# A change to a kernel

A Trainium2 kernel in raw Bass. Each change is traced through the code before it is run; then its result is given, and at the end why.

## The inputs

From the reference program:

~~~python
D_MODEL = 1024
BATCH = 1
SEQ = 512
DEPTH = 1
DEC_BATCH = 8
DEC_SEQ = 8
PAST_LEN = 2048
PAGE_SIZE = 128
HEAD_DIM = 64
MIX_WIDTH = D_MODEL
A_WIDTH = MIX_WIDTH // 2
B_WIDTH = MIX_WIDTH - A_WIDTH
A_HEADS = A_WIDTH // HEAD_DIM
B_HEADS = B_WIDTH // (2 * HEAD_DIM)
B_VDIM = 2 * HEAD_DIM
DILATIONS = ((128, 1), (512, 4), (2048, 16))
WINDOW_MAX = 2048
BAND_BLOCK = 128
D_FF = ((8 * D_MODEL // 3 + 127) // 128) * 128
ROPE_THETA = 10000.0
LN_EPS = 1e-5
RMS_EPS = 1e-5
DEEPNORM_ALPHA = (2.0 * DEPTH) ** 0.25
DEEPNORM_BETA = (8.0 * DEPTH) ** -0.25
FFN_RES = 0.5
N_ADA = 9
QKV_SPLITS = (A_WIDTH, 2 * A_WIDTH, 3 * A_WIDTH,
              3 * A_WIDTH + 2 * B_HEADS * HEAD_DIM,
              3 * A_WIDTH + 4 * B_HEADS * HEAD_DIM)
QKV_WIDTH = 3 * A_WIDTH + 4 * B_HEADS * HEAD_DIM + B_HEADS * B_VDIM
kernel_name = "hybrid_dilated_diff_attn_decoder_step"
_drawn_inputs = setup_inputs
def setup_inputs(seed: int = 0) -> dict:
    key = jax.random.key(seed)
    ks = jax.random.split(key, 24)
    f32 = jnp.float32
    n_pages = PAST_LEN // PAGE_SIZE
    n_pool = (DEC_BATCH * n_pages * 5) // 4
    w_buf = min(WINDOW_MAX, PAST_LEN)
    def nrm(k, shape, scale=1.0):
        return jax.random.normal(k, shape, f32) * scale
    perm = jax.random.permutation(ks[8], n_pool)
    page_table = perm[: DEC_BATCH * n_pages].reshape(DEC_BATCH, n_pages).astype(jnp.int32)
    return {
        "x_prompt": nrm(ks[0], (BATCH, SEQ, D_MODEL)),
        "x_sample": nrm(ks[1], (DEC_BATCH, DEC_SEQ, D_MODEL)),
        "c_prompt": nrm(ks[2], (BATCH, D_MODEL)),
        "c_sample": nrm(ks[3], (DEC_BATCH, D_MODEL)),
        "cache_win_k": nrm(ks[4], (DEPTH, DEC_BATCH, w_buf, A_HEADS, HEAD_DIM)),
        "cache_win_v": nrm(ks[5], (DEPTH, DEC_BATCH, w_buf, A_HEADS, HEAD_DIM)),
        "cache_diff_k": nrm(ks[6], (DEPTH, n_pool, PAGE_SIZE, B_HEADS, 2, HEAD_DIM)),
        "cache_diff_v": nrm(ks[7], (DEPTH, n_pool, PAGE_SIZE, B_HEADS, B_VDIM)),
        "page_table": page_table,
        "ln_g": 1.0 + nrm(ks[9], (DEPTH, 3, D_MODEL), 0.02),
        "ln_b": nrm(ks[10], (DEPTH, 3, D_MODEL), 0.02),
        "w_ada": nrm(ks[11], (DEPTH, D_MODEL, N_ADA * D_MODEL), D_MODEL ** -0.5),
        "b_ada": nrm(ks[12], (DEPTH, N_ADA * D_MODEL), 0.02),
        "ffn1_w_in": nrm(ks[13], (DEPTH, D_MODEL, 2 * D_FF), D_MODEL ** -0.5),
        "ffn1_w_out": nrm(ks[14], (DEPTH, D_FF, D_MODEL), DEEPNORM_BETA * D_FF ** -0.5),
        "ffn2_w_in": nrm(ks[15], (DEPTH, D_MODEL, 2 * D_FF), D_MODEL ** -0.5),
        "ffn2_w_out": nrm(ks[16], (DEPTH, D_FF, D_MODEL), DEEPNORM_BETA * D_FF ** -0.5),
        "w_qkv": nrm(ks[17], (DEPTH, D_MODEL, QKV_WIDTH), D_MODEL ** -0.5),
        "w_o": nrm(ks[18], (DEPTH, MIX_WIDTH, D_MODEL), DEEPNORM_BETA * MIX_WIDTH ** -0.5),
        "diff_lambda": nrm(ks[19], (DEPTH, 4, HEAD_DIM), 0.1),
        "subln_g": 1.0 + nrm(ks[20], (DEPTH, B_VDIM), 0.02),
    }
def setup_inputs(seed=0):
    import zlib
    import numpy as np
    out = dict(_drawn_inputs(seed))
    spreads = {}
    factors = {'diff_lambda': 3.619, 'subln_g': 29.619, 'cache_win_k': 3.828, 'cache_win_v': 3.541}
    for name, (base, spread) in spreads.items():
        noise = np.random.default_rng([zlib.crc32(name.encode()), seed]).standard_normal(out[name].shape)
        drawn = base * np.exp(spread * noise) if base else spread * noise
        out[name] = __import__('jax').numpy.asarray(drawn.astype(out[name].dtype))
    for name, factor in factors.items():
        out[name] = (out[name] * factor).astype(out[name].dtype)
    return out
~~~

## The kernel

This version passes the check below. Parts that the changes do not touch are left out, as marked.

~~~python
import math
from contextlib import ExitStack
import concourse.bass as bass
import numpy as np
from concourse import mybir
F32 = mybir.dt.float32
F32R = mybir.dt.float32r
I32 = mybir.dt.int32
ALU = mybir.AluOpType
ACT = mybir.ActivationFunctionType
AX_X = mybir.AxisListType.X
ds = bass.ds
P = 128
D = 1024
DB = D // P
NPR = 512
PT_ = NPR // P
NB = 8
NS = 8
NSM = NB * NS
T = NPR + NSM
# ... lines 22 to 26 left out
NC_ = 1 + NB
# ... lines 28 to 30 left out
QW = 512
E = 64
# ... lines 33 to 39 left out
SCALE = E ** -0.5
MASKED = -1e30
WCH = HB * P
# ... lines 43 to 50 left out
A_CHUNKS = (3, 3, 2, 2)
B_CHUNKS = (4, 4, 4, 4)
KV_TILES = A_TILES + NPAGE
RING = KV_TILES // 2
NEWW = 2 * NSM - NS
TILES = PT_ + 1
HALF = D // 2
GATES = (2, 5, 8)
PART = {0: 0, 1: 1, 3: 2, 4: 3, 6: 4, 7: 5}
MIX = 4
def constants():
    inv = (np.float32(10000.0) ** (-np.arange(0, E, 2, dtype=np.float32) / np.float32(E))).astype(np.float32)
    pos = np.concatenate([np.arange(NPR), np.tile(PAST + np.arange(NS), NB)]).astype(np.float32)
    ang = pos[:, None] * inv[None, :]
    rope = np.zeros((P, PT_ + 1, 2, E // 2), np.float32)
# ... lines 66 to 91 left out
def build(nc, x_prompt, x_sample, c_prompt, c_sample, win_k, win_v, diff_k, diff_v, page_table, ln_g, ln_b,
# ... lines 93 to 95 left out
    with ExitStack() as ctx:
        sems = {}
        def sem(name):
            if name not in sems:
                sems[name] = ctx.enter_context(nc.semaphore(name))
            return sems[name]
        at = [nc.sbuf_base + (-nc.sbuf_base) % 64]
        def place(name, shape, dt=F32, offset=None):
            size = int(np.prod(shape[1:])) * 4
            where = at[0] if offset is None else offset
            if offset is None:
                at[0] += (size + 63) // 64 * 64
            assert where + size <= nc.sbuf_usable_end, name
            return nc.alloc_sbuf_tensor_at(name, shape, dt, offset=where), where + (size + 63) // 64 * 64
        ident, _ = place("ident", [P, P])
        one_v, _ = place("one_v", [P, P])
        modT, _ = place("modT", [P, len(PART), DB, NC_])
        colT, _ = place("colT", [P, 128])
        stat, _ = place("stat", [P, 64])
        fuse, _ = place("fuse", [P, DB, NC_])
        sel, _ = place("sel", [P, 4, P])
        pages, _ = place("pages", [1, NB * NPAGE], I32)
        xreg = at[0]
        x_tok, _ = place("x_tok", [P, TILES, D])
        xT, _ = place("xT", [P, DB, T], offset=xreg)
# ... lines 121 to 125 left out
        wlo, treg = place("wlo", [P, 2, WCH], F32R)
        tmp, _ = place("tmp", [P, 4, T])
        hreg = at[0]
        hhi, _ = place("hhi", [P, DB, T], F32R)
        hlo, hend = place("hlo", [P, DB, T], F32R)
        mix_pair, _ = place("mix_pair", [P, DB, 2 * NSM], F32R, offset=treg + 2 * T * 4)
        gate_low, _ = place("gate_low", [P, 2, HALF], offset=treg)
        gate_high, _ = place("gate_high", [P, 2, HALF], offset=treg + 2 * T * 4)
        norm, o = place("norm", [P, TILES, 16], offset=treg - 960)
        assert o <= treg
# ... lines 136 to 146 left out
        assert o <= slots
        wada = [place(f"wada{n}", [P, DB // 2, D], offset=slots + (n + 2) % 4 * AHALF)[0] for n in range(4)]
        ctok, o = place("ctok", [NC_, D], offset=hreg)
        csil, o = place("csil", [NC_, D], offset=o)
        rows, o = place("rows", [P, P], offset=o)
        lamb, o = place("lamb", [P, 4, E], offset=o)
        lamp, o = place("lamp", [P, 2, E], offset=o)
        assert o <= hend
        QT, o = place("QT", [P, 8, T], offset=freg)
        KT, o = place("KT", [P, 8, T], offset=o)
        V, o = place("V", [P, 2, PT_ + 1, QW], offset=o)
        PTo = o
        rot, o = place("rot", [P, PT_ + 1, QW], offset=o)
        rab, o = place("rab", [P, 2, QW], offset=o)
        PTd, o3 = place("PTd", [P, NPAGE + 1, P], offset=PTo)
# ... lines 162 to 177 stand in the diff
        PTp0, o = place("PTp0", [P, PT_, NPR], offset=wreg[0])
        VH0, o = place("VH0", [P, PT_, P], offset=o)
        PP, o = place("PP", [P, 4, NPR], offset=o)
        QP, o = place("QP", [P, 2, 2, P], offset=o)
# ... lines 182 to 185 left out
        assert o <= treg
        f2, o = place("f2", [P, HB, 2 * T], F32R, offset=freg)
        gate_mix0, _ = place("gate_mix0", [P, 2, HALF], offset=freg + 8 * T * 4)
        hf, _ = place("hf", [P, DB, T], offset=o - DB * T * 4)
        quarters3, _ = place("quarters3", [P, 3, 4, TH], offset=o)
        quarter1, _ = place("quarter1", [P, 4, TH], offset=freg + 2 * (HB - 2) * T * 4)
        sumhi, o = place("sumhi", [P, 3, 4, TH], F32R, offset=o)
        sums, _ = place("sums", [P, 3, 4, TH], offset=o)
# ... lines 194 to 196 left out
        for n in range(3):
            w32_c.append(place(f"w32_c{n}", [P, 2 * QW], offset=oc)[0])
            wlo_c.append(place(f"wlo_c{n}", [P, 2 * QW], F32R, offset=oc)[0])
            whi_c.append(place(f"whi_c{n}", [P, 2 * QW], F32R, offset=oc + 2 * QW * 4)[0])
            oc += 4 * QW * 4
# ... lines 202 to 217 left out
        gate_mix1, _ = place("gate_mix1", [P, 2, HALF], offset=rings + 11 * 512)
        turned_h, _ = place("turned_h", [P, 2, 4, P], offset=rings + 11 * 512)
        lnrow = []
        for l, (a, b) in enumerate(((rings + 11 * 512, rings + 19 * 512), (treg + 2 * T * 4, treg), (sreg, sreg + D * 4))):
# ... lines 222 to 227 left out
        assert o <= treg
        first_raw, _ = place("first_raw", [P, 4, P], offset=freg + (2 * HB - 2) * T * 4)
        first_lo, o = place("first_lo", [P, 4, P], F32R, offset=freg + (2 * HB - 2) * T * 4)
        first_hi, o = place("first_hi", [P, 4, P], F32R, offset=o)
        assert o <= freg + 2 * HB * T * 4
        ps = ctx.enter_context(nc.psum_tensor("ps", [P, 8, 512], F32))
        block = ctx.enter_context(nc.Block())
        def pairs(eng, n, body, tail=0, head=1):
# ... lines 236 to 242 left out
        STANDARD = 9
        class Weights:
            def __init__(self, name, chunks, width, base=0):
                self.chunks, self.width, self.base = chunks, width, base
                self.landed = [sem(f"{name}_landed{slot}") for slot in range(2)]
                self.hi, self.lo, self.used = sem(name + "_hi"), sem(name + "_lo"), sem(name + "_used")
        in1 = Weights("w_in", 2 * STANDARD, DB * P)
        qkv = Weights("w_qkv", 24, 2 * QW, 3)
        def load_chunk(ph, c, slot, src, nk):
            if not (isinstance(c, int) and c < 2):
                nc.sync.wait_ge(ph.lo, ph.base + c - 1)
            dst = w32[:, slot, 0:ph.width].rearrange("p (k n) -> p k n", k=nk)
            nc.sync.dma_start(dst, src).then_inc(ph.landed[slot], 16)
        def split_hi(ph, c, slot):
            n = c // 2 * 16 if isinstance(c, int) else (c - slot) * 8
            nc.scalar.wait_ge(ph.landed[slot], n + 16)
            if not (isinstance(c, int) and c < 2):
                nc.scalar.wait_ge(ph.used, ph.base + c - 1)
            w = ph.width
            nc.scalar.activation(whi[:, slot, 0:w], w32[:, slot, 0:w], ACT.Copy).then_inc(ph.hi, 1)
# ... lines 263 to 275 left out
        def chunk_products(ph, slot, nk, xhi, xlo, k0, kall, banks, middle=None):
# ... lines 277 to 288 left out
            m.then_inc(ph.used, 1)
# ... lines 290 to 298 left out
        def first_half(half):
            ds_ = slice(4 * half, 4 * half + 4)
            return ds_, tmp[:, 2, half * 4 * NSM:(half + 1) * 4 * NSM].rearrange("p (d s) -> p d s", s=NSM)
        def first_scalar():
# ... lines 303 to 307 left out
            def lower(d):
                eng.wait_ge(sem("step_rest"), d + 1)
                eng.activation(hlo[:, d, 0:NPR], tmp[:, d % 2, 0:NPR], ACT.Identity, bias=modT[:, 0, d, 0:1],
                               scale=1.0).then_inc(sem("step_hlo"), 1)
            for half in range(2):
# ... lines 313 to 326 left out
                eng.activation(hhi[:, ds_, NPR:T], hs, ACT.Copy).then_inc(sem("step_shi"), 1)
# ... lines 328 to 394 left out
        def first_sums_scalar(f):
            eng = nc.scalar
            for i in (1, 2, 3):
                eng.wait_ge(sem("t_sum"), 4 * f + max(i, 3 if f == 0 and i == 2 else i))
                eng.activation(sumhi[:, i - 1], sums[:, i - 1], ACT.Copy).then_inc(sem("t_hi"), 1)
        def fourth_hi(f):
            eng = nc.scalar
            if f == 0:
                eng.wait_ge(in1.used, 2 * STANDARD)
# ... lines 404 to 406 left out
            eng.activation(hhi[:, 0:4, TH:T], fourth_sum(f), ACT.Copy).then_inc(sem("t_hi"), 1)
# ... lines 408 to 432 left out
        gates_d = nc.dram_tensor("gates", [len(GATES), NSM + 1, D], F32, kind="Internal").ap()
# ... lines 434 to 438 left out
        def gate_stores():
            eng = nc.sync
            eng.wait_ge(sem("grow"), len(GATES))
            for n in range(len(GATES)):
                for j in range(4):
                    cols = slice(256 * j, 256 * (j + 1))
                    eng.dma_start(gates_d[n, NSM:NSM + 1, cols], brow[n][32 * j:32 * j + 1, :]).then_inc(sem("gate_rows"), 16)
                    dst = gates_d[n, 0:NSM, cols].rearrange("(b s) n -> b s n", s=NS)
# ... lines 447 to 480 left out
        def ln_rows(l):
            for row, src in zip(lnrow[l], (ln_g, ln_b)):
                nc.sync.dma_start(row[:], src[:, l, :].to_broadcast([P, D])).then_inc(sem("rows_landed"), 16)
# ... lines 484 to 655 left out
        def tile_upper(l, t):
            eng = nc.scalar
            for b in range(2):
                eng.wait_ge(sem("n_mod"), PT_ * DB * l + DB * t + 4 * b + 4)
                eng.activation(hhi[:, 4 * b:4 * b + 4, t * P:(t + 1) * P], tile_h(l, t, b), ACT.Copy).then_inc(sem("n_hi"), 1)
# ... lines 661 to 680 left out
        def sample_upper(l):
            eng = nc.scalar
            eng.wait_ge(sem("n_smod"), 2 * l + 2)
            eng.activation(sample_parts(l)[0], sample_h(l), ACT.Copy).then_inc(sem("n_hi"), 1)
# ... lines 685 to 728 left out
        def apart_upper():
            eng = nc.scalar
            eng.wait_ge(sem("apart_landed"), 48)
            for n in range(3):
                eng.activation(whi_c[n][:], w32_c[n][:], ACT.Copy).then_inc(qkv.hi, 1)
        def apart_lower(n):
            eng = nc.vector
            eng.wait_ge(qkv.hi, n + 1)
            eng.tensor_tensor(wlo_c[n][:], w32_c[n][:], whi_c[n][:].bitcast(F32), ALU.subtract).then_inc(qkv.lo, 1)
# ... lines 738 to 765 left out
        def standard_first():
            pe = nc.tensor
            for half in range(2):
# ... lines 769 to 781 left out
                for k in range(4 * half, 4 * half + 4):
                    for gu in range(2):
                        m = block_products(in1, gu, k, hhi, hlo, k, DB, 2 * gu, 1)
                        if k == DB - 1:
                            m.then_inc(in1.used, 1)
# ... lines 787 to 804 left out
        def standard_scalar(j):
            eng = nc.scalar
            last = j == STANDARD - 1
# ... lines 808 to 816 left out
            eng.wait_ge(in1.used, 2 * j + 1)
# ... lines 818 to 825 left out
        def standard_vector(j):
            eng = nc.vector
            last = j == STANDARD - 1
# ... lines 829 to 832 left out
            eng.wait_ge(in1.used, 2 * j + 2)
# ... lines 834 to 897 left out
        def ring_loads(f, w_in, w_out):
# ... lines 899 to 902 left out
            for g, (ffn, kind, n) in enumerate(GROUPS):
# ... lines 904 to 910 left out
                if g == first + 1:
                    if f == 0:
                        gate_stores()
                        eng.wait_ge(in1.used, 2 * STANDARD)
# ... lines 915 to 917 left out
                for i in operands(g) if kind == "out" else (A11, S1, A12, A22):
# ... lines 919 to 924 left out
                    dst = ring_raw[g % 2][i][:]
                    if kind == "out":
                        p, h, q = n // 4, n // 2 % 2, n % 2
                        k = p * HB + 7 * q + operands(g).index(i)
                        src = wo_[:, k, h * HALF:(h + 1) * HALF]
                        dst = dst.rearrange("p a n -> p (a n)")
                    else:
                        k0, c0 = (4 if i in (A12, A22) else 0), (FF if i in (S1, A22) else 0) + n * P
                        src = wi[:, k0:k0 + 4, c0:c0 + P]
                    eng.dma_start(dst, src).then_inc(landed_sem(g, i), 16)
# ... lines 935 to 949 left out
        def ring_sums(g):
# ... lines 951 to 953 left out
            def free(i):
# ... lines 955 to 971 left out
        def ring_hi_part(g, i):
# ... lines 973 to 980 left out
            eng.activation(hi_of(g, i)[:], raw_of(g, i)[:], ACT.Copy).then_inc(sem("g_hi"), 1)
# ... lines 982 to 1070 left out
        def copy_first(f, u):
# ... lines 1072 to 1078 left out
            eng.activation(s[:, TH:T], ps[:, unit_banks(u)[0], 0:TH], ACT.Copy).then_inc(sem("u_act"), 1)
# ... lines 1080 to 1092 left out
        def unit_hi(f, u):
# ... lines 1094 to 1096 left out
            eng.activation(f2[:, u % HB, 0:T], s, ACT.Copy).then_inc(sem("u_act"), 1)
# ... lines 1098 to 1271 left out
        def first_load(i, half):
            n = 2 * half + i
            wa = w_ada.rearrange("l (k p) n -> p (l k) n", p=P)
            dst = wada[n][:].rearrange("p a n -> p (a n)").rearrange("p (k n) -> p k n", k=DB)
            src = wa[:, :, i * D + half * (D // 2):i * D + (half + 1) * (D // 2)]
            nc.sync.dma_start(dst, src).then_inc(sem(f"ada_landed{n}"), 16)
# ... lines 1278 to 1288 left out
        def first_row(i, half):
# ... lines 1290 to 1294 left out
            eng.activation(modrow[:, i * P:(i + 1) * P], ps[:, 4 + i, half * P:(half + 1) * P],
                           ACT.Copy).then_inc(sem("mod_row"), 1)
# ... lines 1297 to 1301 left out
        def first_vector(i, half):
# ... lines 1303 to 1305 left out
            src = ps[:, 6 + i, half * P:(half + 1) * P].rearrange("p (j c) -> p j c", j=4)[:, :, 0:NC_]
            dst = modT[:, i, 4 * half:4 * half + 4, :]
            b = colT[:, i * DB + 4 * half:i * DB + 4 * half + 4].unsqueeze(2).to_broadcast([P, 4, NC_])
            eng.tensor_tensor(dst, src, b, ALU.add).then_inc(sem("mod_bias"), 1)
            eng.wait_ge(sem("mod_bias"), n + 1)
            eng.tensor_scalar(dst, dst, float(i), 1.0, ALU.add, ALU.mult).then_inc(sem("mods"), 1)
# ... lines 1312 to 1330 left out
        def ada_row(i):
# ... lines 1332 to 1336 left out
            eng.activation(modrow[:], ps[:, 4 + i % 2, 0:256], ACT.Copy).then_inc(sem("mod_row"), 1)
# ... lines 1338 to 1344 left out
        def ada_vector(i):
# ... lines 1346 to 1353 left out
            src = ps[:, 6 + i % 2, 0:256].rearrange("p (h j c) -> p j h c", h=2, j=4)[:, :, :, 0:NC_]
            dst = modT[:, PART[i], :, :].rearrange("p (j h) c -> p j h c", h=2)
            b = colT[:, i * DB:(i + 1) * DB].rearrange("p (j h) -> p j h", h=2).unsqueeze(3).to_broadcast([P, 4, 2, NC_])
            eng.tensor_tensor(dst, src, b, ALU.add).then_inc(sem("mod_bias"), 1)
# ... lines 1358 to 1360 left out
        def start_sync():
# ... lines 1362 to 1369 left out
            eng.dma_start(lamb[:].rearrange("p a b -> p (a b)"),
                          diff_lambda.rearrange("l a e -> l (a e)").to_broadcast([P, 4 * E])).then_inc(sem("pages"), 16)
# ... lines 1372 to 1411 left out
        def start_scalar():
# ... lines 1413 to 1417 left out
            eng.activation(cT[:, :, 0:NC_], ps[:, 0, 0:DB * 16].rearrange("p (k c) -> p k c", c=16)[:, :, 0:NC_],
                           ACT.Copy).then_inc(sem("cT"), 1)
            eng.wait_ge(sem("lam"), 2)
            eng.activation(stat[:, 0:2], stat[:, 0:2], ACT.Exp).then_inc(sem("lam_exp"), 1)
            for k in range(DB):
                eng.wait_ge(sem("x_turned"), k + 1)
                eng.activation(xT[:, k, 0:NPR], ps[:, k % 3, :], ACT.Copy).then_inc(sem("x_copied"), 1)
# ... lines 1425 to 1442 left out
        ROTS = (0, 1, 3, 4)
        VS = (2, 5)
# ... lines 1445 to 1451 left out
        def qkv_weights(n):
# ... lines 1453 to 1455 left out
            return whi[:, slot, 0:2 * QW], wlo[:, slot, 0:2 * QW]
        def wait_weights(eng, n):
            eng.wait_ge(qkv.lo, n + 1)
        def qkv_sync(load):
# ... lines 1460 to 1467 left out
            def store(g):
                op, os_ = (flat(a) for a in outs[g])
                for t in range(PT_ + 1):
# ... lines 1471 to 1475 left out
                    src = rot[0:n, t, :] if g in ROTS else V[0:n, VS.index(g), t, :]
                    dst = op[t * P:(t + 1) * P, :] if t < PT_ else os_
                    eng.dma_start(dst, src).then_inc(sem(f"kept{g}"), 16)
            eng.wait_ge(sem("g_used"), count_before(group_of(0, "out", 4)))
            for n in range(APART):
                eng.dma_start(w32_c[n][:].rearrange("p (k n) -> p k n", k=2),
                              w[:, 2 * n:2 * n + 2, 0:QW]).then_inc(sem("apart_landed"), 16)
            eng.wait_ge(sem("g_used"), count_before(group_of(1, "in", 0)))
            for g in range(6):
                for c in range(4):
                    if 4 * g + c >= APART:
                        m = qkv_number(4 * g + c)
                        load_chunk(qkv, m, m % 2, w[:, 2 * c:2 * c + 2, g * QW:(g + 1) * QW], 2)
                if g == 0:
                    eng.wait_ge(sem("n_lo"), 9)
                    ln_rows(0)
                    eng.dma_start(ropet[:].rearrange("p a b c -> p (a b c)"), rope_d).then_inc(sem("tables"), 16)
                    eng.dma_start(mask_a[:], mask_a_d).then_inc(sem("tables"), 16)
                    eng.dma_start(past_a[:], past_a_d).then_inc(sem("tables"), 16)
                if g == 5:
                    eng.wait_ge(sem("x_aff"), 2 * TILES)
                    load(0, 0, 0)
# ... lines 1498 to 1505 stand in the diff
            eng.wait_ge(sem("qkv_read"), 4 * (PT_ + 1))
# ... lines 1507 to 1518 stand in the diff
        def wait_value(eng, g, t):
            if t < PT_:
                eng.wait_ge(sem("vout"), VS.index(g) * PT_ + t + 1)
# ... lines 1522 to 1533 left out
        def tile_summed(eng, g, t):
            if t < PT_:
                eng.wait_ge(sem("qkv_sum"), PT_ * g + t + 1)
            else:
                eng.wait_ge(qkv.used, 4 * g + 4)
        TURNS = ((), (0, 1), (2, 3), ())
        def sample_products(g, c):
            m = None
            for k in range(2):
                for n, w in enumerate(qkv_weights(4 * g + c)):
                    m = nc.tensor.matmul(ps[:, qkv_bank(g, PT_), :], pair[:, 2 * c + k, :], w[:, k * QW:(k + 1) * QW],
                                         start=(c == 0 and k == 0 and n == 0), stop=(c == 3 and k == 1 and n == 1))
            return m
        def prompt_products(g, c, t):
            m = None
            whi_n, wlo_n = qkv_weights(4 * g + c)
            for k in range(2):
                kk = 2 * c + k
                wh, wl = whi_n[:, k * QW:(k + 1) * QW], wlo_n[:, k * QW:(k + 1) * QW]
# ... lines 1553 to 1556 left out
        def first_projections():
# ... lines 1558 to 1574 left out
            for c in range(APART):
                sample_products(0, c).then_inc(qkv.used, 1)
        def qkv_tensor():
            pe = nc.tensor
            first_projections()
            for g in range(6):
                for c in range(4):
                    if 4 * g + c >= APART:
# ... lines 1583 to 1598 left out
                        m.then_inc(qkv.used, 1)
# ... lines 1600 to 1602 left out
        def qkv_scalar():
            eng = nc.scalar
            def copy_turned(g, t):
# ... lines 1606 to 1608 left out
                dst = (QT if g in (0, 3) else KT)[:, 4 * (g // 3):4 * (g // 3) + 4, t * P:t * P + n]
                src = ps[:, 6 + r % 2, :].rearrange("p (f t) -> p f t", f=4)[:, :, 0:n]
                eng.activation(dst, src, ACT.Copy, scale=(SCALE if g in (0, 3) else 1.0)).then_inc(sem("qk_copied"), 1)
            def copy_v(g, t):
                tile_summed(eng, g, t)
                eng.activation(V[:, VS.index(g), t, :], ps[:, qkv_bank(g, t), :], ACT.Copy).then_inc(sem("vout"), 1)
            for g in range(6):
                for c in range(4):
                    if 4 * g + c >= APART:
                        m = qkv_number(4 * g + c)
                        split_hi(qkv, m, m % 2)
# ... lines 1620 to 1626 left out
                            copy_turned(g - 1, t)
            copy_turned(4, PT_)
            for t in range(PT_):
                copy_v(5, t)
        AFFINE_AT = ((1, 2), (1, 3), (2, 2), (2, 3), (3, 2))
        def qkv_vector():
            eng = nc.vector
            both = tmp[0:NSM, 3, 0:QW]
            def add_samples(g, out):
                b = qkv_bank(g, PT_)
                eng.tensor_copy(out, ps[0:NSM, b, :]).then_inc(sem("half"), 1)
                eng.wait_ge(sem("half"), g + 1)
                return eng.tensor_tensor(out, out, ps[NSM:2 * NSM, b, :], ALU.add)
            def sample_v(g):
                tile_summed(eng, g, PT_)
                add_samples(g, V[0:NSM, VS.index(g), PT_, :]).then_inc(sem("sample_vout"), 1)
            def rotate(g, t):
# ... lines 1644 to 1648 left out
                if t == PT_:
                    add_samples(g, both).then_inc(sem("both"), 1)
                    eng.wait_ge(sem("both"), ROTS.index(g) + 1)
                src = (both if t == PT_ else ps[:, qkv_bank(g, t), :]).rearrange("p (h e) -> p h e", e=E // 2)
                tab = lambda i: ropet[0:n, t, i, :].unsqueeze(1).to_broadcast([n, 2 * 8, E // 2])
                half = lambda i: rab[0:n, i, :].rearrange("p (h e) -> p h e", e=E // 2)
                eng.tensor_tensor(half(0), src, tab(0), ALU.mult).then_inc(sem("rope_cos"), 1)
                eng.tensor_tensor(half(1), src, tab(1), ALU.mult).then_inc(sem("qkv_read"), 1)
# ... lines 1657 to 1663 left out
                q = lambda i: rab[0:n, i, :].rearrange("p (h two e) -> p h two e", two=2, e=E // 2)
                o = rot[0:n, t, :].rearrange("p (h two e) -> p h two e", two=2, e=E // 2)
                eng.tensor_tensor(o[:, :, 0, :], q(0)[:, :, 0, :], q(1)[:, :, 1, :], ALU.subtract).then_inc(sem("rot"), 1)
                eng.tensor_tensor(o[:, :, 1, :], q(0)[:, :, 1, :], q(1)[:, :, 0, :], ALU.add).then_inc(sem("rot"), 1)
            for g in range(6):
                for c in range(4):
                    if 4 * g + c >= APART:
                        m = qkv_number(4 * g + c)
                        split_lo(qkv, m, m % 2)
# ... lines 1673 to 1682 left out
        QUARTERS = 8
        LAG = 5
        DRAIN = 6
        HEADS = 4 * 2 + 4
# ... lines 1687 to 1692 stand in the diff
            return CH[m][c] * P
        def landed_at(b, m, c):
            return 16 * (b * (DMAS[0][c] + DMAS[1][c]) + DMAS[0][c] + m * DMAS[1][c])
        def first_tile(i):
            return sum(CH[k // 4][k % 4] for k in range(i))
        def ring_tile(i, k):
            return (first_tile(i) + k) % RING
        def freed_quarters(b, i):
            old = KV_TILES * b + first_tile(i + 1) - 1 - RING
# ... lines 1702 to 1738 left out
            return VH1 if pm == 0 and i >= 4 else VH0
        def norm_head(b, i, run, at_quarter):
            return run == 1 and not (isinstance(b, int) and b == 4) and i == at_quarter
        rms = VH1[:].rearrange("p a b -> p (a b)")
# ... lines 1743 to 1748 stand in the diff
            rest = [w[:, :, PAST - DENSE:PAST].rearrange("l b (g two q r) h e -> (l b) g two q (r h e)", two=2, q=REST_Q, r=A_REST)
# ... lines 1750 to 1759 stand in the diff
                if m == 1:
                    page = numbers[b, i]
                last = is_v and isinstance(b, int) and (b, i) == (LAST, 7)
                free = freed_quarters(b, i)
                if last:
                    eng.wait_ge(sem("d_kt"), 4 * (QUARTERS * LAST + 6))
# ... lines 1766 to 1774 stand in the diff
                    if tile < A_EVERY:
# ... lines 1776 to 1786 stand in the diff
            eng = nc.sync
            def body(b, run):
                for i in quarters(b):
                    if alive(b) and (b, i) not in ((0, 0), (0, 1), (0, 2), (0, 3), (0, 4)):
                        load(b, i, 0)
# ... lines 1792 to 1794 left out
                    if alive(vb) and (vb, vi) not in ((0, 0), (0, 1), (0, 2), (0, 3)):
                        load(vb, vi, 1)
            each_sequence(body)
        def attend_pool():
            eng = nc.gpsimd
            eng.memset(stat[:, 6:7], 0.0).then_inc(sem("d_zero"), 1)
            eng.wait_ge(qkv.used, qkv.chunks)
            eng.memset(QB[:], 0.0).then_inc(sem("d_zero"), 1)
# ... lines 1803 to 1805 left out
            def body(b, run):
                pm = mixer_of(b, run)
                for i in quarters(b):
# ... lines 1809 to 1812 left out
                    if c == 0:
                        if positive(n - 4):
                            eng.wait_ge(sem("d_sc"), n - 4)
                        for h in range(2):
                            r = slice(h * E, (h + 1) * E)
                            eng.tensor_copy(QB[r, m, :, h * NS:(h + 1) * NS],
                                            QT[r, 4 * m:4 * m + 4, ds(b * NS + NPR, NS)]).then_inc(sem("d_qb"), 1)
                        eng.wait_ge(sem("d_qb"), 4 * b + 2 * m + 2)
                    if i % 2 == 0:
# ... lines 1822 to 1824 left out
                        for h in range(2):
                            r = slice(h * E, (h + 1) * E)
# ... lines 1827 to 1829 left out
                    if pm == 1 and i == 6 or pm == 0 and i in (2, 6):
# ... lines 1831 to 1835 left out
                        if pm == 1:
                            src = V[:, 1, 0:PT_, ds(b * P - 4 * P, P)]
                        else:
                            src = V[:, 0, 0:PT_, ds(b * P + i // 4 * E, E)]
                        eng.tensor_copy(head_values(pm, i)[:, :, 0:(P if pm else E)], src).then_inc(sem("p_values"), 1)
                        eng.wait_ge(sem("p_values"), hd + 1)
            over_sequences(eng, body)
        def attend_tensor():
# ... lines 1844 to 1846 left out
            def turn_keys(b, i, f):
# ... lines 1848 to 1850 left out
                if f == 0:
                    pe.wait_ge(sem(f"k_landed{c}"), landed_at(b, m, c))
                if positive(2 * q + f // 2):
                    pe.wait_ge(sem("d_kcv" if f % 2 else "d_kca"), 2 * q + f // 2)
                for k in range(nt):
                    mm = pe.transpose(ps[:, f % 2, k * kw:(k + 1) * kw], k_ring[:, ring_tile(i, k), f * P:(f + 1) * P], ident[0:kw, 0:kw])
                mm.then_inc(sem("d_kt"), 1)
            def scores(b, i):
                m, c = divmod(i, 4)
                w, q = chunk_keys(m, c), QUARTERS * b + i
                pe.wait_ge(sem("d_kca"), 2 * q + 2)
                pe.wait_ge(sem("d_kcv"), 2 * q + 2)
# ... lines 1863 to 1869 stand in the diff
                m = i // 4
                pe.wait_ge(sem("d_qb"), 4 * b + 2 * m + 2)
                pe.wait_ge(sem("p_max"), QUARTERS * b + i + 1)
                for f in range(4):
                    mm = pe.matmul(ps[32 * f:32 * f + 32, 5, 0:NSM], QB[:, m, f, :], KT[:, 4 * m + f, NPR:T], start=True, stop=True,
                                   tile_position=(0, 32 * f))
                mm.then_inc(sem("d_snew"), 1)
            def turn_weights(b, i, new, bank=3, prompt_turns=0):
# ... lines 1878 to 1883 left out
                if bank != 3:
                    pe.wait_ge(sem("d_kca"), 2 * QUARTERS * NB)
                    pe.wait_ge(sem("d_kcv"), 2 * QUARTERS * NB)
                elif isinstance(b, int) and (b, i) == (LAST, 7):
                    pe.wait_ge(sem("d_ptc"), 5 * u + 1)
                elif not new and positive(5 * u + c):
                    pe.wait_ge(sem("d_ptc"), 5 * u + c + (c > 0))
                if new:
                    mm = pe.transpose(ps[0:NSM, 2, 0:P], S[m][:, WID[m]:WID[m] + NSM], ident[:])
                else:
                    t0, kw = tile0(m, c), P
                    for k in range(CH[m][c]):
                        o = (t0 + k) * P
                        mm = pe.transpose(ps[0:kw, bank, k * P:(k + 1) * P], S[m][:, o:o + kw], ident[:])
                mm.then_inc(sem("d_pt"), 1)
# ... lines 1899 to 1905 stand in the diff
                pe.wait_ge(sem(f"v_landed{c}"), landed_at(b, m, c))
                pe.wait_ge(sem("d_ptc"), 5 * u + c + 2)
                if c == 0 and positive(2 * u):
                    pe.wait_ge(sem("d_out"), 2 * u)
                for k in range(CH[m][c]):
                    tile = tile0(m, c) + k
                    kw = P
                    for f in range(4):
                        mm = pe.matmul(ps[32 * f:32 * f + 32, 4, 0:P], PTd[0:kw, tile, 32 * f:32 * f + 32],
                                       tile_of(b, i, k)[:, f * P:(f + 1) * P], start=(tile == 0), stop=(tile == sum(CH[m]) - 1),
# ... lines 1916 to 1921 left out
                mm.then_inc(sem("d_pv"), 1)
            def prompt_scores(b, i):
# ... lines 1924 to 1930 left out
                for h in range(2):
                    r = slice(h * E, (h + 1) * E)
                    pe.matmul(ps[:, 5 + h, 0:w], QP[r, h, q % 2, :], KT[r, ds(b, 1), 0:w].rearrange("p a t -> p (a t)"), start=True,
                              stop=True, tile_position=(h * E, 0)).then_inc(sem("p_score"), 1)
            def prompt_turn(b, i, pm, lb, li):
# ... lines 1936 to 1943 left out
                src = (i - pm) % 4
                for kt in range(q + 1):
                    mm = pe.transpose(ps[:, 3, kt * P:(kt + 1) * P], PP[:, src, kt * P:(kt + 1) * P], ident[:])
                mm.then_inc(sem("p_turn"), 1)
            def prompt_values_both(b):
# ... lines 1949 to 1952 left out
                for kt in range(PT_):
                    for h, (w, x) in enumerate(((VH0, PTp0), (VH1, PTp1))):
                        mm = pe.matmul(ps[h * E:(h + 1) * E, 7, kt * P:NPR], w[:, kt, 0:E], x[:, kt, kt * P:NPR], start=(kt == 0),
                                       stop=(kt == PT_ - 1), tile_position=(0, h * E), skip_group_check=True)
                mm.then_inc(sem("p_pv"), 2)
            def prompt_values(b):
# ... lines 1959 to 1965 left out
                for kt in range(PT_):
                    mm = pe.matmul(ps[:, 7, kt * P:NPR], VH0[:, kt, :], PTp0[:, kt, kt * P:NPR], start=(kt == 0), stop=(kt == PT_ - 1),
                                   skip_group_check=True)
                mm.then_inc(sem("p_pv"), 1)
            def mean_head(squares_):
                for j in range(PT_):
                    mm = pe.matmul(ps[32 * j:32 * j + 32, 7, 0:P], one_v[:, 0:32], squares_[:, j * P:(j + 1) * P], start=True,
                                   stop=True, tile_position=(0, 32 * j))
                mm.then_inc(sem("r_mean"), 1)
            def spread_head(inverse):
                for j in range(PT_):
                    mm = pe.matmul(ps[:, 7, j * P:(j + 1) * P], sel[:, j, :], inverse[:, 0:P], start=True, stop=True)
                mm.then_inc(sem("r_mean"), 1)
# ... lines 1979 to 2045 left out
        def attend_scalar():
            eng = nc.scalar
            col = lambda k, i: stat[:, k + i % 4:k + i % 4 + 1]
            def evacuate(b, i, f):
                m, c = divmod(i, 4)
                w, q = chunk_keys(m, c), QUARTERS * b + i
# ... lines 2052 to 2058 stand in the diff
                eng.activation(PP[:, i % 4, 0:w], PP[:, i % 4, 0:w], ACT.Exp, bias=col(12, i), scale=1.0,
                               accum_out=col(16, i)).then_inc(sem("p_exp"), 1)
            def prompt_copy(b, i, pm):
                h, q = step_of(pm, i)
                eng.wait_ge(sem("p_turn"), turn_of(pm, b, i) + 1)
                free = heads_before(pm, b)
                if q == 0 and positive(free):
                    eng.wait_ge(sem("p_pv"), free)
                src = ps[:, 3, 0:(q + 1) * P].rearrange("p (k t) -> p k t", t=P)
                eng.activation(turned(pm, i)[:, 0:q + 1, q * P:(q + 1) * P], src, ACT.Copy).then_inc(sem("p_copied"), 1)
            def copy_weights(b, i, new, bank=3):
# ... lines 2070 to 2075 left out
                if new:
                    eng.activation(PTd[0:NSM, NPAGE, :], ps[0:NSM, 2, 0:P], ACT.Copy).then_inc(sem("d_ptc"), 1)
                else:
                    t0, nt, kw = tile0(m, c), CH[m][c], P
                    eng.activation(PTd[0:kw, t0:t0 + nt, :], ps[0:kw, bank, 0:nt * P].rearrange("p (t r) -> p t r", r=P),
                                   ACT.Copy).then_inc(sem("d_ptc"), 1)
# ... lines 2082 to 2124 left out
        def attend_vector():
            eng = nc.vector
            col = lambda k, i: stat[:, k + i % 4:k + i % 4 + 1]
            def evacuate(b, i, f):
                m, c = divmod(i, 4)
                w, q = chunk_keys(m, c), QUARTERS * b + i
# ... lines 2131 to 2137 stand in the diff
                if positive(n):
                    eng.wait_ge(sem("p_neg"), n)
                eng.wait_ge(sem("p_score"), n + 1)
                eng.tensor_tensor_reduce(out=PP[:, i % 4, 0:w], in0=ps[:, 5 + i % 2, 0:w], in1=mask, scale=1.0, scalar=MASKED,
# ... lines 2142 to 2144 left out
            def prompt_norm(b, i, pm):
# ... lines 2146 to 2153 left out
                elif h == 1:
# ... lines 2155 to 2169 left out
            def body(b, run):
                for i in quarters(b):
# ... lines 2172 to 2180 left out
                    if c == 1 and alive(b - 1):
# ... lines 2182 to 2184 left out
                        if m == 0:
                            for h in range(2):
                                r = slice(h * E, (h + 1) * E)
# ... lines 2188 to 2244 left out
            def keep_first():
                eng.wait_ge(sem("d_ot"), 2 * LAST + 1)
                for h in range(2):
                    r = slice(h * E, (h + 1) * E)
# ... lines 2249 to 2287 left out
            eng.reciprocal(tmp[:, 1, 0:4 * NSM], tmp[:, 1, 0:4 * NSM]).then_inc(sem("r_rs"), 1)
            eng.wait_ge(sem("r_rs"), 5)
            eng.scalar_tensor_tensor(out=QT[:, 4:8, NPR:T], in0=QT[:, 4:8, NPR:T], scalar=stat[:, 4:5],
                                     in1=tmp[:, 1, 0:4 * NSM].rearrange("p (f s) -> p f s", f=4),
# ... lines 2292 to 2314 left out
        def mix_upper(n):
            eng = nc.scalar
            eng.wait_ge(sem(f"m_landed{n // 2}"), 32)
            eng.activation(mix_hi[n][:], mix_raw[n][:], ACT.Copy).then_inc(sem("m_whi"), 1)
# ... lines 2319 to 2322 left out
        def mix_tensor():
# ... lines 2324 to 2331 left out
            for k in range(4):
# ... lines 2333 to 2338 left out
                if k == 1:
                    pe.wait_ge(sem("m_sq"), 1)
                    pe.matmul(ps[:, 4, 0:4 * NSM], one_v[:], tmp[:, 0, 0:4 * NSM], start=True, stop=True).then_inc(sem("r_mean"), 1)
# ... lines 2342 to 2396 left out
        def mix_scalar():
            eng = nc.scalar
            def upper(d):
                eng.activation(hhi[:, d, 0:NPR], QT[:, d, 0:NPR], ACT.Copy).then_inc(sem("m_hhi"), 1)
            def upper_samples(half):
                rows_ = slice(4 * half, 4 * half + 4)
                eng.activation(mix_pair[:, rows_, 0:NSM], QT[:, rows_, NPR:T], ACT.Copy).then_inc(sem("m_hhi"), 1)
# ... lines 2404 to 2417 left out
            eng.activation(tmp[:, 1, 0:4 * NSM], ps[:, 4, 0:4 * NSM], ACT.Sqrt, bias=stat[:, 5:6], scale=1.0).then_inc(sem("r_std"), 1)
# ... lines 2419 to 2425 left out
        def end_sync():
            eng = nc.sync
            for t in range(TILES):
                eng.wait_ge(sem("y_done"), t + 1)
                dst = y_prompt[0, t * P:(t + 1) * P, :] if t < PT_ else y_sample.rearrange("b s d -> (b s) d")
                eng.dma_start(dst, x_tok[0:tokens(t), t, :]).then_inc(sem("y_kept"), 16)
# ... lines 2432 to 2435 left out
        def _(sp):
# ... lines 2437 to 2440 left out
            load = attend_loads()
# ... lines 2442 to 2516 left out
~~~

## The check

Each version is built for the chip and then run in the instruction-level simulator with its race detector on. The run must end, and the outputs must be finite and agree with the reference within bounds. A version can fail by a data race, a semaphore race, a deadlock, NaN or inf, wrong values, a read of memory that it has not written, or a refusal by the build. The simulator fills memory that was never written with NaN and refuses most reads of bytes that still belong to an earlier tile.

## Change 1, to the kernel above

~~~diff
--- before.py
+++ after.py
@@ -162,16 +162,23 @@
         S0, o3 = place("S0", [P, A_KEYS + NSM], offset=o3)
         assert o3 <= o
         k_ring, o4 = place("k_ring", [P, RING, QW], offset=o)
-        ropet, _ = place("ropet", [P, PT_ + 1, 2, E // 2], offset=o + (RING - 1) * QW * 4)
-        pair, _ = place("pair", [P, DB, 2 * NSM], F32R, offset=o + (RING - 3) * QW * 4)
+        ropet, _ = place("ropet", [P, PT_ + 1, 2, E // 2], offset=treg + 3 * T * 4)
+        pair, _ = place("pair", [P, DB, 2 * NSM], F32R, offset=treg)
         mask_a, o = place("mask_a", [P, NPR], offset=o4)
         past_a, o = place("past_a", [P, A_KEYS], offset=o)
-        v_ring, o = place("v_ring", [P, RING, QW], offset=hreg)
-        KC, o = place("KC", [P, 4, QW], offset=o)
+        VFIRST = sum(A_CHUNKS[0:2])
+        hmid = hreg + DB * T * 4
+        v_first, o = place("v_first", [P, VFIRST, QW], offset=hreg)
+        assert o <= hreg + 6 * T * 4
+        KC0, o = place("KC0", [P, 2, QW], offset=o)
         QB, o = place("QB", [P, 2, 4, 32], offset=o)
         On, o = place("On", [P, P], offset=o)
         part, o = place("part", [P, 4, NS], offset=o)
+        assert o <= hmid
+        v_rest, o = place("v_rest", [P, RING - VFIRST, QW], offset=hmid)
+        KC1, o = place("KC1", [P, 2, QW], offset=o)
         assert o <= hend
+        KC = [KC0[:, f % 2, :] if f < 2 else KC1[:, f % 2, :] for f in range(4)]
         S1, o = place("S1", [P, PAST + NSM], offset=treg)
         assert o <= hreg
         S = (S0, S1)
@@ -1498,8 +1505,16 @@
                     load(0, 1, 0)
                     load(0, 2, 0)
                     load(0, 3, 0)
+                    eng.wait_ge(sem("k_landed0"), landed_at(0, 0, 0))
+                    load(0, 4, 0, BEFORE)
                 if g - 1 in outs:
                     store(g - 1)
+            eng.wait_ge(qkv.used, qkv.chunks - 2)
+            load(0, 0, 1)
+            load(0, 2, 1)
+            load(0, 3, 1)
+            eng.wait_ge(qkv.used, qkv.chunks - 1)
+            load(0, 1, 1)
             eng.wait_ge(sem("kept1"), 16 * (PT_ + 1))
             eng.wait_ge(sem("kept4"), 16 * (PT_ + 1))
             eng.wait_ge(sem("qk_turned"), 4 * (PT_ + 1))
@@ -1507,12 +1522,7 @@
             eng.wait_ge(qkv.used, qkv.chunks)
             eng.wait_ge(sem("tables"), 3 * 16)
             eng.dma_start(new_ab[:].rearrange("p a c -> p (a c)"), new_ab_d).then_inc(sem("tables"), 16)
-            eng.wait_ge(sem("k_landed0"), landed_at(0, 0, 0))
-            load(0, 4, 0)
-            load(0, 0, 1)
-            load(0, 1, 1)
-            load(0, 2, 1)
-            load(0, 3, 1)
+            load(0, 4, 0, BEHIND)
             eng.dma_start(mask_b[:], mask_b_d).then_inc(sem("mask_landed"), 16)
             store(5)
             eng.wait_ge(qkv.used, qkv.chunks)
@@ -1687,6 +1697,8 @@
         CH = (A_CHUNKS, B_CHUNKS)
         WID = (A_KEYS, PAST)
         DMAS = ((1, 1, 1, 1), (4, 4, 4, 4))
+        FITS = RING - sum(A_CHUNKS)
+        BEFORE, BEHIND = range(FITS), range(FITS, B_CHUNKS[0])
         def tile0(m, c):
             return sum(CH[m][:c])
         def chunk_keys(m, c):
@@ -1743,6 +1755,11 @@
         rms_last = k_ring[:, 5, :]
         LAST = NB - 1
         VALUES_LAST = 1
+        def value_tiles(r, n):
+            if r < VFIRST:
+                assert r + n <= VFIRST
+                return v_first[:, r:r + n, :]
+            return v_rest[:, r - VFIRST:r - VFIRST + n, :]
         def attend_loads():
             eng = nc.sync
             every = [w.rearrange("l b (p j) h e -> (l b) p j (h e)", j=STEP) for w in (win_k, win_v)]
@@ -1750,10 +1767,10 @@
                     for w in (win_k, win_v)]
             pool = [diff_k.rearrange("l n p h c e -> (l n) p (h c e)"), diff_v.rearrange("l n p h v -> (l n) p (h v)")]
             numbers = {}
-            def load(b, i, is_v):
+            def load(b, i, is_v, tiles=None):
                 m, c = divmod(i, 4)
                 n, tile = CH[m][c], tile0(m, c)
-                if m == 1 and not is_v:
+                if m == 1 and not is_v and tiles in (None, BEFORE):
                     numbers[b, i] = nc.values_load_multi_w_load_instructions(
                         pages[0:1, ds(b * NPAGE + tile, n)], engines=[mybir.EngineType.SP], min_val=0,
                         max_val=diff_k.shape[1] - 1)[1]
@@ -1766,9 +1783,9 @@
                     eng.wait_ge(sem("v_landed3"), landed_at(LAST, 0, 3))
                 elif free and is_v:
                     eng.wait_ge(sem("d_pv"), free)
-                elif free:
+                elif free and tiles != BEFORE:
                     eng.wait_ge(sem("d_kt"), 4 * free)
-                ring = v_ring if is_v else k_ring
+                circle = lambda r, n: value_tiles(r, n) if is_v else k_ring[:, r:r + n, :]
                 s = sem(f"{'kv'[is_v]}_landed{c}")
                 if m == 0:
                     r0 = ring_tile(i, 0)
@@ -1776,11 +1793,11 @@
                         src = every[is_v][ds(b, 1), :, tile:tile + n, :].rearrange("a p t c -> (a p) t c")
                     else:
                         src = rest[is_v][ds(b, 1), :, 1, :, :].rearrange("a g q c -> (a g) q c")
-                    eng.dma_start(ring[:, r0:r0 + n, :], src).then_inc(s, 16)
+                    eng.dma_start(circle(r0, n), src).then_inc(s, 16)
                 else:
-                    for k in range(n):
+                    for k in tiles or range(n):
                         src = pool[is_v][ds(page[k], 1), :, :].rearrange("a p c -> (a p) c")
-                        dst = k_ring[:, VALUES_LAST + k, :] if last else ring[:, ring_tile(i, k), :]
+                        dst = k_ring[:, VALUES_LAST + k, :] if last else circle(ring_tile(i, k), 1)[:, 0, :]
                         eng.dma_start(dst, src).then_inc(s, 16)
             return load
         def attend_sync(load):
@@ -1863,7 +1880,7 @@
                 if positive(q):
                     pe.wait_ge(sem("d_smax"), q)
                 for f in range(4):
-                    mm = pe.matmul(ps[32 * f:32 * f + 32, 2, 0:w], QB[:, m, f, :], KC[:, f, 0:w], start=True, stop=True,
+                    mm = pe.matmul(ps[32 * f:32 * f + 32, 2, 0:w], QB[:, m, f, :], KC[f][:, 0:w], start=True, stop=True,
                                    tile_position=(0, 32 * f))
                 mm.then_inc(sem("d_sc"), 1)
             def scores_new(b, i):
@@ -1899,7 +1916,7 @@
             def tile_of(b, i, k):
                 if isinstance(b, int) and (b, i) == (LAST, 7):
                     return k_ring[:, VALUES_LAST + k, :]
-                return v_ring[:, ring_tile(i, k), :]
+                return value_tiles(ring_tile(i, k), 1)[:, 0, :]
             def values(b, i):
                 m, c = divmod(i, 4)
                 u = 2 * b + m
@@ -2052,7 +2069,7 @@
                 eng.wait_ge(sem("d_kt"), 4 * q + f + 1)
                 if f == 0 and positive(q):
                     eng.wait_ge(sem("d_sc"), q)
-                eng.activation(KC[:, f, 0:w], ps[:, 0, 0:w], ACT.Copy).then_inc(sem("d_kca"), 1)
+                eng.activation(KC[f][:, 0:w], ps[:, 0, 0:w], ACT.Copy).then_inc(sem("d_kca"), 1)
             def prompt_exp(b, i, pm):
                 n, w = QUARTERS * b + i, (step_of(pm, i)[1] + 1) * P
                 eng.wait_ge(sem("p_neg"), n + 1)
@@ -2131,7 +2148,7 @@
                 eng.wait_ge(sem("d_kt"), 4 * q + f + 1)
                 if f == 1 and positive(q):
                     eng.wait_ge(sem("d_sc"), q)
-                eng.tensor_copy(KC[:, f, 0:w], ps[:, 1, 0:w]).then_inc(sem("d_kcv"), 1)
+                eng.tensor_copy(KC[f][:, 0:w], ps[:, 1, 0:w]).then_inc(sem("d_kcv"), 1)
             def prompt_top(b, i, pm):
                 n, w = QUARTERS * b + i, (step_of(pm, i)[1] + 1) * P
                 mask = (mask_b if pm else mask_a)[:, NPR - w:NPR]
~~~

### Trace

1. The diff, in order.
- `ropet` moves from the tail of `k_ring` to `treg + 3 * T * 4`, and `pair` moves to `treg`.
- `v_ring` splits into `v_first` (6 tiles at `hreg`) and `v_rest` (7 tiles at `hmid`). `KC` splits into `KC0` and `KC1`, and `QB`, `On`, `part` move.
- `qkv_sync` loads tiles `BEFORE` of key quarter 4 at `g == 5`. It loads value quarters 0, 2, 3 after `qkv.used >= chunks - 2` and quarter 1 after `chunks - 1`.
- The later block keeps only `load(0, 4, 0, BEHIND)`.
- `FITS`, `BEFORE`, `BEHIND` and `value_tiles` are new. `load` gains `tiles`.
- `KC[f]` replaces `KC[:, f, ...]` in scores and evacuations; values read through `value_tiles`.

2. Sizes. T = 576, so one `tmp` row is 2304 bytes and `hhi` is 18432 bytes. `A_CHUNKS` sums to 10 and the quoted value path has 16 pages, so KV_TILES = 26 and RING = 13. VFIRST = 6, so `v_first` is 12288 bytes, below the asserted 6 * 2304 = 13824. `KC0` ends at 16384, `QB` (1024) at 17408, `On` (512) at 17920, `part` (128) at 18048, below `hmid` at 18432. From `hmid`, `v_rest` takes 14336 and `KC1` 4096, ending at 18432 exactly, which is `hend`. The asserts hold with zero bytes left in the second half.

3. Does any chunk straddle the split? Mixer 0 chunks start at ring tiles 0, 3, 6, 8 with lengths 3, 3, 2, 2; the second ends at 6 exactly, so the inner assert holds. Mixer 1 goes one tile at a time: quarter 4 uses 10, 11, 12, 0. Every 26 tiles the ring repeats, so these slots serve each sequence. `KC[0..3]` name four distinct 2048-byte rows. No aliasing arises.

4. Are the early value loads ordered after the projections' reads? Chunk c of a group reads blocks 2c and 2c+1 of `hhi` and `hlo`. `qkv.chunks` is 24, so `qkv.used >= 22` means that group 5 has finished c = 0 and c = 1, freeing blocks 0 to 3, 9216 bytes of each buffer. `load(0, 0, 1)` writes `hhi` bytes 0 to 6144. `load(0, 2, 1)` and `load(0, 3, 1)` write `v_rest` tiles 0 to 3, `hlo` bytes 0 to 8192. Both fit. `load(0, 1, 1)` writes bytes 6144 to 12288, reaching block 5, which c = 2 reads; the wait for 23 covers it. `used` rises on the product itself, and the Trainium skill's PSUM page says an engine-attached update fires on completion. These writes are ordered.

5. Key quarter 4. FITS = 3, so `BEFORE` is tiles 0 to 2 in ring slots 10, 11, 12, and `BEHIND` is tile 3 in slot 0. `tiles or range(n)` is nonempty for both. `numbers[0, 4]` is filled by the `BEFORE` call and reused. Total increments on `k_landed0` are 1 + 4 = 5, so 80, equal to `landed_at(0, 1, 0)` = 16 * 5. The `BEFORE` call follows a wait for the first 16. Slot 0 is guarded: `freed_quarters(0, 4)` starts from old = 14 - 1 - 13 = 0, and only `BEFORE` skips the `d_kt` wait. Older uses of slots 10 to 12 beyond `ropet` and `pair` cannot all be seen.

6. Can `BEHIND` deadlock? It waits for quarter 0's four transposes. Those need `k_landed0`, already issued, and the evacuations into `KC`. `new_ab` is issued before it, and `mask_b` was already issued after this same `d_kt` wait. The value loads are now earlier. No cycle appears in the printed lines.

7. Where do the moved tables land? `wlo, treg = place("wlo", ...)` returns the end of `wlo`, and `tmp, _ = place("tmp", [P, 4, T])` follows at that address. So `pair`, 8 * 128 * 4 = 4096 bytes, covers `tmp` row 0 and part of row 1 (4608 bytes in two rows). `ropet`, 5 * 2 * 32 * 4 = 1280 bytes, covers `tmp[:, 3, 0:320]`. Who else uses row 3 during the projections?

8. `qkv_vector` has `both = tmp[0:NSM, 3, 0:QW]`, that is partitions 0 to 63, columns 0 to 511 of the same row. The diff leaves it alone. For every group in `ROTS`, at `t == PT_`, `add_samples(g, both)` does `tensor_copy(out, ps[0:NSM, b, :])` and then an in-place add. That overwrites all 320 floats of `ropet` on partitions 0 to 63.

9. By hand for g = 0, t = 4. The wait on `both` reaches 1, so the sum has been written. Then `tab(0)` is `ropet[0:64, 4, 0, :]`, floats 256 to 287 of the row, and these now hold projected sample values 256 to 287 instead of cosines. `half(0)` multiplies `src` by them, and `half(1)` multiplies by floats 288 to 319 in place of sines. The sample query of group 0 is therefore wrong in all 64 rows.

10. Is the table reloaded? The only printed load of `ropet` stands under `if g == 0`. For g = 1, t = 0, `tab(0)` reads floats 0 to 31 on all 128 partitions, and partitions 0 to 63 still hold the group 0 sample sums. Prompt rotations of groups 1, 3 and 4 are spoiled too, in half of each tile. `rot` goes out through `store(g)`, so the kept keys differ directly.

11. Would a race be reported first at this overlap? The table's readers and the writer of `both` are all on Vector, and the copy-to-add and add-to-read steps have waits on `half` and `both`. The DMA into `ropet` is counted on `tables`; Vector's wait on it lies in lines left out (1673 to 1682). The fill is finite data, not unwritten bytes, so neither NaN nor a refused read follows from it. Softmax subtracts a maximum, so scores stay finite.

12. `pair` in rows 0 and 1: `sample_parts` and `sample_h` are left out, so whether the norm's temporaries share these rows when `pair` is written cannot be settled. `S1` also lies on both tables from `treg`; its writers belong to the attention. A race there remains possible but unshown.

13. Forecast. The certain fault is `both` overwriting `ropet` in `tmp` row 3, on every schedule, with finite and badly wrong rotated queries and keys. The value loads and split rings close. A race around the moved tables in unseen lines ranks second. Wrong values are expected.

Verdict before the run: it gives wrong values (chance of passing: 3 in 100).

### Result

The version read memory that it had not written, or went out of bounds.

~~~text
RuntimeError: Attempt to read data for sbuf tensor ropet_93 (id: 50) accessed memory that's potentially conflicting with
  - tmp_62 (line 109, 
~~~

## Trying a fix

Step 8 found the overlap: the message names `ropet_93` as the tensor read and `tmp_62` as the conflicting one, which fits `both` in `tmp` row 3 over the table. The message is cut after `line 109,`. A repair has to part the two; row 2 is clear of `pair` and `ropet`.

~~~diff
--- before.py
+++ after.py
@@ -1642,5 +1642,5 @@
         def qkv_vector():
             eng = nc.vector
-            both = tmp[0:NSM, 3, 0:QW]
+            both = tmp[0:NSM, 2, 0:QW]
             def add_samples(g, out):
                 b = qkv_bank(g, PT_)
~~~

`pair` takes floats 0 to 1023 from `treg`, `both` now takes 1152 to 1663, and `ropet` takes 1728 to 2047, so the three are disjoint and `S1` still covers them only afterwards. The semaphores around `both` are unchanged. The risk is a left-out user of `tmp` row 2, or a race of the moved tables or early value loads that the refused read hid. A pass is more likely than not. Chance of passing: 72 in 100.

The patched version passed the check.

The pass confirms that moving `both` off row 3 is enough in the simulator, with every other line of the change kept; the patched version was not run on a chip. The patch cures the fault, adds no wait and gives up no part of the change. Moving `ropet` to row 2 instead would also part the two, but no run tested that. That no left-out line uses row 2 in conflict was a guess, and the run found no such conflict. That `S1` covers the three only afterwards also rests on left-out lines, and the run reported no fault there.

## Why change 1 failed

The rule that decides the case is the stated check's: most reads of bytes that still belong to another tile are refused, and this read is one of them. Each write of `both` gives its bytes to `tmp`, and `tab(0)` then reads them as `ropet`. Before the change, the table lay at the tail of `k_ring`, clear of `tmp`. By the code, a chip would be harmed (not run): nothing would refuse the read, and sample sums would stand in for cosines and sines.

The trace in hindsight. Steps 7 to 10 reached the cause. Step 11 went wrong: "The fill is finite data, not unwritten bytes, so neither NaN nor a refused read follows from it." It tested only for unwritten bytes, while the check also refuses most reads of bytes that belong to another tile. The write under `tmp` and the later read under `ropet`, both quoted in steps 8 and 9, showed the refused read before the run. Step 13 carried the same slip into its forecast of wrong values. Wrong values would be the result only where nothing tracks ownership.

Step 2's byte sums and step 5's count of 80 on `k_landed0` recount correctly. Step 12 left `pair` in rows 0 and 1 as a possible second fault; the patched version keeps that placement and passed, so the simulator found none there. That settles nothing about a chip.

To carry over. When a table is moved into scratch memory, list every user of its bytes while the table is live. If one writes them under another name and the table is read again with no reload between, forecast this simulator's refused read ahead of wrong values.
